# A change to a kernel

A Trainium2 kernel in raw Bass. Each change is traced through the code before it is run; then its result is given, and at the end why.

## The inputs

From the reference program:

~~~python
D_MODEL = 1024
BATCH = 1
SEQ = 2048
DEPTH = 1
D_MIX = D_MODEL
D_MLSTM = D_MIX // 2
N_MLSTM_HEADS = 4
MLSTM_HEAD_DIM = D_MLSTM // N_MLSTM_HEADS
D_CONV = D_MIX - D_MLSTM
CONV_WIDTH = 3
CHUNK = 64
FORGET_BIAS_LO = 3.0
FORGET_BIAS_HI = 6.0
N_GROUPS = 4
EXPERTS_PER_GROUP = 8
N_EXPERTS = N_GROUPS * EXPERTS_PER_GROUP
TOP_K = 2
D_FF_EXPERT = D_MODEL // 2
MOE_BLOCK = 128
RMS_EPS = 1e-6
F_OFF = 4 * D_MLSTM + N_MLSTM_HEADS
D_PROJ = 4 * D_MLSTM + 2 * N_MLSTM_HEADS + 3 * D_CONV
SPLIT_POINTS = (
    D_MLSTM,
    2 * D_MLSTM,
    3 * D_MLSTM,
    4 * D_MLSTM,
    4 * D_MLSTM + N_MLSTM_HEADS,
    4 * D_MLSTM + 2 * N_MLSTM_HEADS,
    4 * D_MLSTM + 2 * N_MLSTM_HEADS + D_CONV,
    4 * D_MLSTM + 2 * N_MLSTM_HEADS + 2 * D_CONV,
)
kernel_name = "hymba_mlstm_shortconv_hmoe_block"
_drawn_inputs = setup_inputs
def setup_inputs(seed: int = 0) -> dict:
    key = jax.random.key(seed)
    ks = jax.random.split(key, 16)
    nrm = jax.random.normal
    x = nrm(ks[0], (BATCH, SEQ, D_MODEL), jnp.float32)
    norm_mix = 1.0 + 0.02 * nrm(ks[1], (DEPTH, D_MODEL), jnp.float32)
    w_in = nrm(ks[2], (DEPTH, D_MODEL, D_PROJ), jnp.float32) * (D_MODEL ** -0.5)
    b_in = 0.01 * nrm(ks[3], (DEPTH, D_PROJ), jnp.float32)
    b_in = b_in.at[:, F_OFF:F_OFF + N_MLSTM_HEADS].add(
        jnp.linspace(FORGET_BIAS_LO, FORGET_BIAS_HI, N_MLSTM_HEADS, dtype=jnp.float32))
    conv_w = nrm(ks[4], (DEPTH, CONV_WIDTH, D_CONV), jnp.float32) * (CONV_WIDTH ** -0.5)
    w_out = nrm(ks[5], (DEPTH, D_MIX, D_MODEL), jnp.float32) * (D_MIX ** -0.5)
    norm_ffn = 1.0 + 0.02 * nrm(ks[6], (DEPTH, D_MODEL), jnp.float32)
    w_group = nrm(ks[7], (DEPTH, D_MODEL, N_GROUPS), jnp.float32) * (D_MODEL ** -0.5)
    b_group = 0.01 * nrm(ks[8], (DEPTH, N_GROUPS), jnp.float32)
    w_expert = nrm(ks[9], (DEPTH, D_MODEL, N_EXPERTS), jnp.float32) * (D_MODEL ** -0.5)
    b_expert = 0.01 * nrm(ks[10], (DEPTH, N_EXPERTS), jnp.float32)
    w_gate = nrm(ks[11], (DEPTH, N_EXPERTS, D_MODEL, D_FF_EXPERT), jnp.float32) * (D_MODEL ** -0.5)
    w_up = nrm(ks[12], (DEPTH, N_EXPERTS, D_MODEL, D_FF_EXPERT), jnp.float32) * (D_MODEL ** -0.5)
    w_down = nrm(ks[13], (DEPTH, N_EXPERTS, D_FF_EXPERT, D_MODEL), jnp.float32) * (D_FF_EXPERT ** -0.5)
    norm_final = 1.0 + 0.02 * nrm(ks[14], (D_MODEL,), jnp.float32)
    return {
        'x': x, 'norm_mix': norm_mix, 'w_in': w_in, 'b_in': b_in, 'conv_w': conv_w,
        'w_out': w_out, 'norm_ffn': norm_ffn, 'w_group': w_group, 'b_group': b_group,
        'w_expert': w_expert, 'b_expert': b_expert, 'w_gate': w_gate, 'w_up': w_up,
        'w_down': w_down, 'norm_final': norm_final,
    }
def setup_inputs(seed=0):
    import zlib
    import numpy as np
    out = dict(_drawn_inputs(seed))
    spreads = {}
    factors = {'b_group': 6.146, 'b_expert': 4.629, 'norm_final': 8.26, 'norm_ffn': 2.729}
    for name, (base, spread) in spreads.items():
        noise = np.random.default_rng([zlib.crc32(name.encode()), seed]).standard_normal(out[name].shape)
        drawn = base * np.exp(spread * noise) if base else spread * noise
        out[name] = jnp.asarray(drawn.astype(out[name].dtype))
    for name, factor in factors.items():
        out[name] = (out[name] * factor).astype(out[name].dtype)
    return out
~~~

## The kernel

This version passes the check below. Parts that the changes do not touch are left out, as marked.

~~~python
import math
from contextlib import ExitStack
import concourse.bass as bass
from concourse import mybir
P = 128
F32 = mybir.dt.float32
I32 = mybir.dt.int32
ALU = mybir.AluOpType
ACT = mybir.ActivationFunctionType
AX = mybir.AxisListType
H = 4
CW = 3
NG, EG = 4, 8
CAP = 160
EPS = 1e-6
NEG = -1e30
def build(nc, x, xT_d, w_slots, channel_d, bias_d, w_out, w_router, late_d, gfin_d, w_gu, w_dn, out):
    _, S, D = x.shape
    NE, FF = w_gu.shape[0], w_dn.shape[1] * 256
    DM = D // 2
    DH = DM // H
    KT = D // P
    NTILE = S // P
    CT = 4
    TB = CT * P
    NB = S // TB
    MT = DM // P
    FT = FF // P
    GATES = 4 * DM
    CONV = GATES + 2 * H
    WC = 256
    WG = WC + 2 * H
    SLOTS_B = 14
    E1 = DH + 1
    OVMAX = (2 * S) // CAP
    OVS = 5
    OVG = OVMAX // OVS
    R1 = CAP - P
    TQ = P // R1
    TC = D // TQ
    NR = NG + NE
    QS = float(DH) ** -0.5
    assert DH == P and OVG * OVS == OVMAX and S % TB == 0 and NG * EG == NE and S // CAP < EG * 2
    xd = x.rearrange("b s d -> (b s) d")
    od = out.rearrange("b s d -> (b s) d")
    hn2_d = nc.dram_tensor("hn2_rows", (S + CAP, D), F32, kind="Internal").ap()
# ... lines 47 to 52 stand in the diff
        def S_(name):
            if name not in sems:
                sems[name] = ctx.enter_context(nc.semaphore(name))
            return sems[name]
        def sb(name, shape, dt=F32):
            return ctx.enter_context(nc.sbuf_tensor(name, shape, dt))
        PROJ = ctx.enter_context(nc.psum_tensor("ps_proj", [P, 2, 512], F32))
        SC = ctx.enter_context(nc.psum_tensor("ps_scores", [P, 512], F32))
        RB = ctx.enter_context(nc.psum_tensor("ps_rows", [P, 512], F32))
        NUM = ctx.enter_context(nc.psum_tensor("ps_num", [P, 2, 512], F32))
        STA = ctx.enter_context(nc.psum_tensor("ps_state", [P, 2, 512], F32))
        NBANK = [SC, RB]
        NCOL = KT + 5 * MT + CW * MT + KT
        by_channel = sb("by_channel", [P, NCOL])
        gmix = by_channel[:, 0:KT]
        bcol = by_channel[:, KT:KT + 5 * MT].rearrange("p (i m) -> p i m", m=MT)
        cwc = by_channel[:, KT + 5 * MT:NCOL - KT].rearrange("p (i m) -> p i m", m=MT)
        gffn_c = by_channel[:, NCOL - KT:NCOL]
        bias = sb("bias", [P, 2 * DM + 2 * H])
        bvo = bias[:, 0:2 * DM].rearrange("p (a n) -> p a n", a=2)
        bgt = bias[:, 2 * DM:2 * DM + 2 * H]
        bvd = sb("bvd", [P, WC])
        late = sb("late", [P, D + NR])
        gffn, brt = late[:, 0:D], late[:, D:D + NR]
        wrt = sb("wrt", [P, KT, NR])
        wo = sb("wo", [P, KT, D])
        ident = sb("ident", [P, P])
# ... lines 80 to 86 stand in the diff
        st1 = sb("st1", [P, 2, 4])
        mhalf = sb("mhalf", [P, 1])
        lnq = sb("lnq", [H, 1])
        st2 = sb("st2", [P, 2, 2])
        hnT = sb("hnT", [P, KT, TB])
        ssx = sb("ssx", [P, 3, CT])
        qT = sb("qT", [P, H, TB])
        kT = sb("kT", [P, H, TB])
        vx = sb("vx", [P, CT, H, E1])
        og = sb("og", [P, CT, DM])
        gt = sb("gt", [P, CT, 2 * H])
        cc = sb("cc", [P, 2, TB])
        uu = sb("uu", [P, MT, TB + 2])
        zz = sb("zz", [P, TB])
        rdiag = zz[:].rearrange("p (t c) -> p t c", c=P)
        yT = sb("yT", [P, KT, TB])
        mp = sb("mp", [H, CT + 1])
        dm = sb("dm", [H, CT])
        dg = sb("dg", [H, 2, CT, H])
        cols = sb("cols", [P, 3 * CT * H + 2 * CT * H])
        arg = sb("arg", [P, H, P])
        wint = sb("wint", [P, H, P])
        qw = sb("qw", [P, H, P])
        kw = sb("kw", [P, H, P])
        cst = sb("cst", [P, H, E1])
# ... lines 112 to 120 stand in the diff
        wgu = [wo[:, 2 * j:2 * j + 2, :].rearrange("p a n -> p (a n)") for j in range(NWS)]
        wdh = [og[:].rearrange("p t c -> p (t c)"), vx[:].rearrange("p t h e -> p (t h e)")[:, 0:2 * D]]
        wd = [wdh[f // 2][:, (f % 2) * D:(f % 2 + 1) * D] for f in range(FT)]
        assert D == 2 * FF and FT == 4
        zero_f = sb("zero_f", [80, P])
        order = sb("order", [P, EG])
        eidx = sb("eidx", [P, NE])
        ksteps = sb("ksteps", [P, 2 * EG])
        item_n = sb("item_n", [P, OVMAX])
        SLOTS = P + TQ * R1
        slot_no = sb("slot_no", [P, SLOTS])
        JT = 2 * CT
        tokp = sb("tokp", [P, NB + 1, JT])
        rank = sb("rank", [P, NB + 1, JT])
        expert = sb("expert", [P, NB + 1, JT])
        weight = sb("weight", [P, NB + 1, JT])
        before = sb("before", [P, CT + 1, NE])
        tab = sb("tab", [2 * NE, CAP])
        tab4 = sb("tab4", [2 * NE, P])
        pad = sb("pad", [P, 2])
        jcol = sb("jcol", [P, 1])
        idx = sb("idx", [P, NE + 1], I32)
        idx4 = sb("idx4", [P, NE + 1], I32)
        wgt = sb("wgt", [P, NE + 1])
        wgt4 = sb("wgt4", [P, NE + 1])
        total = sb("total", [P, NE])
        item_e = sb("item_e", [P, OVMAX], I32)
# ... lines 148 to 154 left out
        mask_prod = arg[:].rearrange("p h t -> p (h t)")
        picks = zz[:]
        tok_w = qw[:].rearrange("p h t -> p (h t)")
        hot = [x2[j][:, 0:CT * CAP].rearrange("p (t s) -> p t s", s=CAP) for j in range(2)]
# ... lines 159 to 169 left out
        gfin = ww[1][:, 0:D]
        gfin4 = ww[1][:, D:D + TC]
# ... lines 172 to 181 left out
        KH, TH = KT // 2, TB // 2
        SPLIT = ["q", "q", "k", "k", "cc", "cx", "cb", "cc", "cx", "cb"]
# ... lines 184 to 216 left out
        def target(s, m, t):
            kind = SPLIT[s]
            if kind in ("q", "k"):
                return (qT if kind == "q" else kT)[:, 2 * (s % 2) + m, t * TH:(t + 1) * TH]
            if kind == "cx":
# ... lines 222 to 250 left out
        def ysum(p, i):
            if i == 4:
                return yT[:, 0:KH, (2 * p + 1) * P:(2 * p + 2) * P]
            flat = uu[:, i - 1, 0:TB] if p == 0 else (cc[:, 0, :], cc[:, 1, :], yn[:])[i - 1]
# ... lines 255 to 267 left out
        def v_place(i):
            buf, half = [(buf, half) for i_, buf, half in V_PARTS if i_ == i][0]
# ... lines 270 to 294 left out
        def own_instruction(eng):
            eng.sem_inc(S_("waits_done"), 1)
        block = ctx.enter_context(nc.Block())
        @block.sync
        def _(sp):
            def load_x(b, t):
                row = (b * CT + t) * P
                if not isinstance(b, int):
                    row = nc.s_assert_within(row, TB, S - P)
                sp.dma_start(xin[t][:], xd[bass.ds(row, P)]).then_inc(S_(f"x_loaded{t}"), 16)
            def load_xT(b, half):
                col = b * TB
                if not isinstance(b, int):
                    col = nc.s_assert_within(col, TB, S - TB)
                src = xT_d[4 * half * P:4 * (half + 1) * P, bass.ds(col, TB)]
# ... lines 310 to 327 left out
            with sp.Fori(0, NB) as b:
                for n in range(2, SLOTS_B):
                    if n == 6:
                        slot_free(sp, b, 4)
                        load_v(b, 1)
                        sp.wait_ge(S_("w_v_sums_stored"), 64)
                        load_v(b, 7)
                        continue
                    if n == 7:
                        slot_free(sp, b, 5)
                        load_v(b, 6)
                        load_v(b, 2)
                        for used, i in ((1, 5), (6, 3), (2, 4)):
                            sp.wait_ge(S_("v_part_done"), v_part_end(b, used))
                            own_instruction(sp)
                            load_v(b, i)
                        continue
                    slot_free(sp, b, n - 2)
                    load_w(n)
                    if n == 3:
                        with sp.If(b < 1):
                            sp.dma_start(bias[:], bias_d.partition_broadcast(P)).then_inc(S_("biases_loaded"), 16)
                            sp.dma_start(late[:], late_d.partition_broadcast(P)).then_inc(S_("consts_loaded"), 16)
                            sp.dma_start(wrt[:], w_router.rearrange("p (k n) -> p k n", k=KT)
                                         ).then_inc(S_("consts_loaded"), 16)
                            sp.dma_start(wo[:], w_out.rearrange("p (k n) -> p k n", k=KT)
                                         ).then_inc(S_("wo_loaded"), 16)
                sp.wait_ge(S_("w_out_sums_stored"), 64)
                sp.wait_ge(S_("qw_ready"), (b + 1) * CT)
                own_instruction(sp)
                for n, i in enumerate((1, 2)):
                    sp.dma_start(wsum_out[i].rearrange("p k n -> p (k n)"), wt_d[n]).then_inc(S_(f"w_out_sum_loaded{i}"), 16)
                sp.wait_ge(S_("part_done"), part_end(b, NS - 2, 3))
                own_instruction(sp)
                for t in range(2):
                    load_xres(b, t)
                sp.wait_ge(S_("update_done"), (b + 1) * CT)
                own_instruction(sp)
                sp.dma_start(vflat[:, 0:KH * 512], wt_d[2]).then_inc(S_("w_out_sum_loaded4"), 16)
                with sp.If(b < NB - 1):
                    slot_free(sp, b, SLOTS_B - 2)
                    load_w(0)
                    for t in range(CT):
                        sp.wait_ge(S_("part_done"), part_end(b, NS - 1, 4))
                        own_instruction(sp)
                        load_x(b + 1, t)
                    for half in range(2):
                        sp.wait_ge(S_("part_done"), part_end(b, NS - 1, 4))
                        own_instruction(sp)
                        load_xT(b + 1, half)
                    slot_free(sp, b, SLOTS_B - 1)
                    load_w(1)
                for t in range(2, CT):
                    sp.wait_ge(S_("out_read"), out_read(b, 0, "c11"))
                    own_instruction(sp)
                    sp.wait_ge(S_("residual_added"), b * 6 + (1 if t == 2 else 3))
                    own_instruction(sp)
                    load_xres(b, t)
            def expert_weights(e, first, k):
# ... lines 387 to 398 left out
            sp.dma_start(gfin, gfin_d.partition_broadcast(P)).then_inc(S_("gfin_loaded"), 16)
            for j in range(TQ):
                sp.dma_start(gfin4[j * R1:(j + 1) * R1], gfin_d[j * TC:(j + 1) * TC].partition_broadcast(R1)
# ... lines 402 to 412 left out
        def _(pe):
# ... lines 414 to 432 left out
            def part(b, s, i, place, new):
# ... lines 434 to 444 left out
                x_ = {1: hnT[:, 0:KH, 0:TH], 2: hnT[:, KH:KT, 0:TH], 3: hnT[:, KH:KT, TH:TB],
# ... lines 446 to 452 left out
            def out_part(b, p, i, place, new):
# ... lines 454 to 471 left out
                w_ = {1: wo[:, 0:KH, 0:512], 2: wo[:, KH:KT, 0:512], 3: wo[:, KH:KT, 512:D], 7: wo[:, 0:KH, 512:D],
# ... lines 473 to 477 left out
            def tokens_out(b, kind, s, t, slot, first):
                n = number[(kind, (s, t))]
# ... lines 480 to 487 left out
            def v_part(b, i):
# ... lines 489 to 494 left out
                x_ = {1: hnT[:, 0:KH, 0:TH], 2: hnT[:, KH:KT, 0:TH], 3: hnT[:, KH:KT, TH:TB],
# ... lines 496 to 503 left out
            def norm_rows(b):
                pe.wait_ge(S_("rdiag_ready"), b + 1)
                pe.matmul(RB[:], ones[:], zz[:], start=True, stop=True
# ... lines 507 to 511 left out
            def router_turn(b, t):
                pe.wait_ge(S_("out_read"), x2_whole(b, t))
                for half in range(2):
                    for i in range(4):
                        k = 4 * half + i
                        mm = pe.transpose(NUM[:, half, i * P:(i + 1) * P], x2[t % 2][:, k * P:(k + 1) * P], ident[:])
# ... lines 518 to 531 left out
            def route_table(r):
                pe.wait_ge(S_("hot_ready"), r)
                for i in range(JT):
                    mm = pe.matmul(RB[0:2 * NE, 0:CAP], tok_w[:, i * 2 * NE:(i + 1) * 2 * NE],
                                   hot[i // CT][:, i % CT, :], start=(i == 0), stop=(i == JT - 1))
                mm.then_inc(S_("table_done"), 1)
            def half_ranks(i):
                pe.wait_ge(S_("mask_ready"), NB + i)
                pe.matmul(RB[:, 0:TL * NE], upper[:], picks[:, 384:384 + TL * NE], start=True, stop=False)
                pe.matmul(RB[:, 0:TL * NE], ones[:], before[:, i * TL:(i + 1) * TL].rearrange("p t e -> p (t e)"),
# ... lines 542 to 553 left out
            for b in range(NB):
# ... lines 555 to 574 left out
                for j, bank in enumerate((SC, RB)):
# ... lines 576 to 581 left out
                pe.wait_ge(S_("logits_emptied"), b * CT)
                pe.wait_ge(S_("rows_a_ready"), b + 1)
                pe.wait_ge(S_("rows_exp_ready"), 2 * (b + 1))
                pe.wait_ge(S_("diag_ready"), b + 1)
                for j, r in enumerate((2, 5, 6)):
                    for c in range(CT):
                        o = (j * CT + c) * H
                        pe.transpose(STA[:, 0, o:o + H], rows[r][:, c * P:(c + 1) * P], ident[0:H, 0:H])
                o = 3 * CT * H
                pe.matmul(STA[:, 0, o:o + 2 * CT * H], ones[0:H, :], dg[:].rearrange("h a c g -> h (a c g)"),
                          start=True, stop=True).then_inc(S_("cols_done"), 1)
                conv = [RQ + 1 + 5 * c for c in range(CT)]
                def conv_products(c, g):
                    for r in (range(conv[c], conv[c] + 2), range(conv[c] + 2, conv[c] + 4),
                              range(conv[c] + 4, conv[c] + 5 if c < CT - 1 else NR_))[g]:
                        round_(b, r)
                for c in range(CT):
                    q = b * CT + c
                    cs = slice(c * P, (c + 1) * P)
                    if c == 0:
                        pe.wait_ge(S_("sums_out"), summed(b, RUN - 1, "c21"))
                        pe.wait_ge(S_("v_read"), v_read(b, "c21"))
                    pe.wait_ge(S_("state_ready"), q + 1)
                    for h in range(H):
                        mm = pe.transpose(STA[:, 1, h * P:(h + 1) * P], kT[:, h, cs], ident[:])
                    mm.then_inc(S_("kT_done"), 1)
                    if c == 0:
# ... lines 609 to 619 stand in the diff
                    if c == 0:
                        pe.wait_ge(S_("v_read"), (b + 1) * NVR)
                    pe.wait_ge(S_("probs_ready"), q + 1)
                    pe.wait_ge(S_("qw_ready"), q + 1)
                    if c == 0:
                        pe.wait_ge(S_("hn2T_ready"), b * 2 * CT)
                    else:
                        pe.wait_ge(S_("yn_ready"), q)
                    for h in range(H):
                        o = NUM[:, h // 2, (h % 2) * E1:(h % 2 + 1) * E1]
                        pe.matmul(o, arg[:, h, :], vx[:, c, h, :], start=True, stop=False)
                        mm = pe.matmul(o, qw[:, h, :], cst[:, h, :], start=False, stop=True)
                    mm.then_inc(S_("num_done"), 1)
                    pe.wait_ge(S_("kw_ready"), q + 1)
                    for h in range(H):
                        o = STA[:, h // 2, (h % 2) * E1:(h % 2 + 1) * E1]
                        mm = pe.matmul(o, kw[:, h, :], vx[:, c, h, :], start=True, stop=True)
# ... lines 637 to 642 stand in the diff
                    conv_products(c, 2)
                pe.wait_ge(S_("wo_loaded"), 16)
                pe.wait_ge(S_("consts_loaded"), 16 * NCONST)
                pe.wait_ge(S_("w_out_sums_made"), 4)
                pe.wait_ge(S_("state_ready"), (b + 1) * CT + 1)
                pe.wait_ge(S_("yT_ready"), (b + 1) * CT)
                for p in range(2):
                    if p == 1 and b < NB - 1:
                        norm_rows(b + 1)
                    for i, bank, new in OUT_PARTS:
                        out_part(b, p, i, OUT_BANK[bank], new)
                        if p == 1 and i == 1:
                            router_turn(b, 0)
                        if p == 1 and i == 7:
                            router_logits(b * CT, 0)
                        if p == 1 and i == 6:
                            router_turn(b, 1)
                        if p == 1 and i == 2:
                            router_logits(b * CT + 1, 1)
            router_turn(NB - 1, CT - 2)
            half_ranks(0)
            router_logits(NTILE - 2, CT - 2)
            router_turn(NB - 1, CT - 1)
            router_logits(NTILE - 1, CT - 1)
            pe.wait_ge(S_("table_added"), NB)
            pe.matmul(SC[:, 0:2 * NE], tab[:, 0:P], ident[0:2 * NE, 0:2 * NE], start=True, stop=False,
                      skip_group_check=True)
# ... lines 670 to 676 left out
            GU = [PROJ[:, 0, :], PROJ[:, 1, :], SC[:], RB[:]]
# ... lines 678 to 744 left out
        def _(act):
# ... lines 746 to 756 left out
                    act.activation(hn2T[:, 4 * half:4 * half + 4, :],
                                   NUM[:, half, :].rearrange("p (k t) -> p k t", k=4),
                                   ACT.Copy).then_inc(S_("hn2T_ready"), 1)
            def route_exp(r, tiles):
                ex = picks[:, 0:(NG + 1) * tiles]
                act.wait_ge(S_("route_exp_in"), r)
                act.activation(ex, ex, ACT.Exp).then_inc(S_("route_exp"), 1)
            with act.Fori(0, NB) as b:
                with act.If(b > 0):
                    router_act(b * CT - 2)
                    router_act(b * CT - 1)
                    route_exp(b, CT)
                def exp_o(s):
                    for t in range(CT):
                        sm, k_, per = emptied(number[("o", (s, t))])
                        act.wait_ge(sm, b * per + k_)
                        act.activation(og[:, t, s * WC:(s + 1) * WC], og[:, t, s * WC:(s + 1) * WC], ACT.Exp,
                                       scale=-1.0).then_inc(S_("exp_o_ready"), 1)
                exp_o(0)
                exp_o(1)
                act.wait_ge(S_("gateT_done"), 2 * b + 2)
                for i in range(2):
                    act.wait_ge(S_(f"x2_stored{i}"), 32 * b)
                    act.wait_ge(S_(f"hn2_stored{i}"), 32 * b)
                act.activation(rows[4][:, :], RB[0:H, :], ACT.Abs).then_inc(S_("soft_step"), 1)
                act.wait_ge(S_("soft_step"), 3 * b + 1)
                act.activation(rows[5][:, :], rows[4][:, :], ACT.Exp, scale=-1.0).then_inc(S_("soft_step"), 1)
# ... lines 784 to 795 stand in the diff
                    act.wait_ge(S_("kT_done"), q + 1)
                    for h in range(H):
                        i_ = act.activation(kw[:, h, :], STA[:, 1, h * P:(h + 1) * P], ACT.Copy,
                                            scale=cols[:, WCOL + c * H + h:WCOL + c * H + h + 1])
                    i_.then_inc(S_("kw_ready"), 1)
# ... lines 801 to 807 stand in the diff
                        i_ = act.activation(arg[:, h, :], arg[:, h, :], ACT.Exp, bias=cols[:, o:o + 1])
                    i_.then_inc(S_("decays_ready"), 1)
                    act.wait_ge(S_("ynT_done"), q + 1)
                    act.activation(yT[:, 0:H, c * P:(c + 1) * P], RB[:].rearrange("p (h t) -> p h t", h=H),
                                   ACT.Copy).then_inc(S_("yT_ready"), 1)
                with act.If(b < NB - 1):
                    norm_squares(b + 1)
                def squares_of(t):
                    g = b * CT + t
                    act.wait_ge(S_("out_read"), x2_whole(b, t))
                    own_instruction(act)
                    act.dma_start(x2_d[bass.ds(g * P, P)], x2[t % 2][:]).then_inc(S_(f"x2_stored{t % 2}"), 16)
                    if t >= 2:
                        act.wait_ge(S_(f"hn2_stored{t % 2}"), 16 * (2 * b + t // 2))
                    else:
                        act.wait_ge(S_(f"hn2_stored{t % 2}"), 32 * b)
                    own_instruction(act)
                    act.activation(hn2[t % 2][:], x2[t % 2][:], ACT.Square,
                                   accum_out=st1[:, t % 2, 3:4]).then_inc(S_("ss2_ready"), 1)
                def store_rows(t):
                    g = b * CT + t
                    act.wait_ge(S_("hn2_ready"), g + 1)
                    act.dma_start(hn2_d[bass.ds(g * P, P)], hn2[t % 2][:]).then_inc(S_(f"hn2_stored{t % 2}"), 16)
                squares_of(0)
                squares_of(1)
                store_rows(0)
                router_act(b * CT)
# ... lines 835 to 857 left out
            def silu(k):
                for half in range(2):
# ... lines 860 to 863 left out
                    for m in (2 * half, 2 * half + 1):
                        src = [PROJ[:, 0, :], PROJ[:, 1, :], SC[:], RB[:]][m]
                        i_ = act.activation(sgt[:, m, :], src[:, 0:CAP], ACT.Silu)
                    i_.then_inc(S_("silu_ready"), 1)
            def row_squares(k):
                act.wait_ge(S_("y_emptied"), 3 * k + 2)
                own_instruction(act)
                act.activation(squares, yr[:], ACT.Square, accum_out=ssy[:, 0:1]).then_inc(S_("ss3_ready"), 1)
                act.wait_ge(S_("y_emptied"), 3 * k + 3)
                own_instruction(act)
                act.activation(squares4, yr4, ACT.Square, accum_out=ssy[:, 2:3]).then_inc(S_("ss3_ready"), 1)
            act.wait_ge(S_("weights_ready"), 1)
            x_turned(0)
            with act.Fori(0, NE - 1) as k:
                silu(k)
                x_turned(k + 1)
                row_squares(k)
            silu(NE - 1)
            row_squares(NE - 1)
            act.wait_ge(S_("overflow_ready"), 1)
            n = act.value_load(n_over[0:1, 0:1], min_val=0, max_val=OVMAX)
            with act.Fori(0, OVG) as g:
                with act.If(g * OVS < n):
                    with act.Fori(0, OVS) as j:
                        i = g * OVS + j + NE
                        x_turned(i)
                        silu(i)
                        row_squares(i)
        @block.gpsimd
        def _(pool):
            pool.sem_inc(S_("rs2_ready"), 1)
            m = S_("mask_step")
            pool.memset(ident[:], 0.0).then_inc(m, 1)
# ... lines 897 to 903 stand in the diff
            pool.memset(vx[:, :, :, DH:E1], 1.0).then_inc(m, 1)
# ... lines 905 to 921 stand in the diff
                pool.iota(tile[:, :], pattern=[[step, tile.shape[1]]], base=base, channel_multiplier=0,
                          allow_small_or_imprecise_dtypes=True).then_inc(rc, 1)
            for j in range(1, TQ):
                pool.iota(slot_no[:, P + j * R1:P + (j + 1) * R1], pattern=[[1, R1]], base=P, channel_multiplier=0,
                          allow_small_or_imprecise_dtypes=True).then_inc(rc, 1)
            for j in range(2):
                pool.iota(tokp[:, :, j * CT:(j + 1) * CT], pattern=[[TB, NB + 1], [P, CT]], base=1 - TB,
                          channel_multiplier=1, allow_small_or_imprecise_dtypes=True).then_inc(rc, 1)
            pool.iota(pad[:, 0:1], pattern=[[0, 1]], base=S + 1, channel_multiplier=1,
                      allow_small_or_imprecise_dtypes=True).then_inc(rc, 1)
            pool.memset(zero_f[:], 0.0).then_inc(rc, 1)
            pool.memset(tab[:], 0.0).then_inc(rc, 1)
            pool.memset(before[:], 0.0).then_inc(rc, 1)
            pool.memset(over_pad, 0.0).then_inc(rc, 1)
            pool.wait_ge(rc, 12 + TQ - 1)
            pool.iota(over_pad[:, :, 0:1], pattern=[[1, CAP], [0, 1]], base=S, channel_multiplier=0,
                      allow_small_or_imprecise_dtypes=True).then_inc(rc, 1)
            for j in range(TQ):
                pool.wait_ge(rc, 12 + TQ + j)
                pool.memset(jcol[j * R1:(j + 1) * R1], j).then_inc(rc, 1)
            pool.wait_ge(rc, NRC)
            def norm_scales(b):
                pool.wait_ge(S_("ss_ready"), (b + 1) * CT)
                own_instruction(pool)
                pool.tensor_scalar(ssx[:, 1, :], ssx[:, 0, :], 1.0 / D, EPS, ALU.mult, ALU.add
                                   ).then_inc(S_("ms_ready"), 1)
                pool.wait_ge(S_("ms_ready"), b + 1)
# ... lines 949 to 978 left out
            def w_out_sums():
# ... lines 980 to 996 left out
                for j in range(2):
                    t4 = xres[j][:]
                    i_ = pool.tensor_tensor(quarters(t4), b21[:, 2 * j:2 * j + 2, :], quarters(t2)[:, 2 * j:2 * j + 2, :],
                                            ALU.subtract)
                i_.then_inc(made, 1)
                pool.wait_ge(made, 4)
                for j in range(2):
                    store(2, xres[j][:], slice(j * D, (j + 1) * D))
# ... lines 1005 to 1023 left out
            def clear_spare_rows():
                for rows_d in (hn2_d, x2_d):
                    pool.dma_start(rows_d[S:S + CAP].rearrange("(p r) d -> p (r d)", p=80).rearrange("p (a c) -> p a c", c=P),
                                   zero_f[:].unsqueeze(1).broadcast_to([80, 2 * D // P, P])
# ... lines 1028 to 1031 left out
            with pool.Fori(0, NB) as b:
# ... lines 1033 to 1047 left out
                for t in range(CT):
# ... lines 1049 to 1051 left out
                    pool.tensor_scalar(st2[:, t % 2, 0:1], st1[:, t % 2, 3:4], 1.0 / D, EPS, ALU.mult,
# ... lines 1053 to 1085 left out
            def rows_out(k, col):
                def inverse_rms(j):
                    own_instruction(pool)
                    pool.tensor_scalar(rsy[:, 0, j:j + 1], ssy[:, j:j + 1], 1.0 / D, EPS, ALU.mult, ALU.add
# ... lines 1090 to 1184 left out
        def _(dve):
            def norm_diagonals(b):
                dve.wait_ge(S_("rs_ready"), b + 1)
                for t in range(CT):
                    i_ = dve.tensor_scalar(rdiag[:, t, :], ident[:], ssx[:, 2, t:t + 1], None, ALU.mult)
                i_.then_inc(S_("rdiag_ready"), 1)
            def norm_scaled(b, half):
                dve.wait_ge(S_("norm_rows_done"), b + 1)
                dve.wait_ge(S_(f"xT_loaded{half}"), 16 * (b + 1))
                for k in range(4 * half, 4 * half + 4):
                    dve.scalar_tensor_tensor(out=hnT[:, k, :], in0=hnT[:, k, :], scalar=gmix[:, k:k + 1], in1=RB[:],
# ... lines 1196 to 1201 left out
            def x_sums(b, which):
                b11, b12 = hnT[:, 0:KH, 0:TH], hnT[:, 0:KH, TH:TB]
                b21, b22 = hnT[:, KH:KT, 0:TH], hnT[:, KH:KT, TH:TB]
# ... lines 1205 to 1233 left out
            class Route:
# ... lines 1235 to 1286 left out
                def masks(self):
                    T = self.T
                    for j, oh in enumerate((self.oh1, self.oh2)):
                        i_ = dve.tensor_tensor(self.mk[:, j].rearrange("p t (g e) -> p t g e", g=NG),
                                               oh.unsqueeze(2).broadcast_to([P, T, NG, EG]),
                                               self.ohg.unsqueeze(3).broadcast_to([P, T, NG, EG]), ALU.mult)
                    self.then(i_)
# ... lines 1294 to 1324 left out
                def one_hot(self):
                    for j in range(2):
                        h_ = self.hots[j]
                        w = list(h_.shape)
                        i_ = dve.tensor_tensor(h_, slot_no[:, 0:w[2]].unsqueeze(1).broadcast_to(w),
                                               self.kept(rank)[:, j].unsqueeze(2).broadcast_to(w), ALU.is_equal)
                        if j == 0 and self.T == TL:
                            i_.then_inc(S_("first_hot_ready"), 1)
                    self.then(i_)
                    dve.sem_inc(S_("hot_ready"), 1)
            def route_added(r):
                dve.wait_ge(S_("table_done"), r)
                dve.tensor_tensor(tab[:], tab[:], RB[0:2 * NE, 0:CAP], ALU.add).then_inc(S_("table_added"), 1)
# ... lines 1338 to 1344 left out
            with dve.Fori(0, NB) as b:
# ... lines 1346 to 1486 left out
                dve.scalar_tensor_tensor(out=rows[7][:, :], in0=RB[0:H, :], scalar=0.0, in1=rows[6][:, :],
# ... lines 1488 to 1490 left out
                dve.tensor_tensor_scan(rows[0][:, :], cmask[:], rows[7][:, :], 0.0, ALU.mult, ALU.add
                                       ).then_inc(step, 1)
                dve.tensor_tensor_scan(rows[1][:, :], rows[7][:, :], SC[0:H, :], mp[:, 0:1], ALU.add, ALU.max
# ... lines 1494 to 1496 left out
                dve.tensor_tensor(rows[2][:, :], SC[0:H, :], rows[0][:, :], ALU.subtract
                                  ).then_inc(S_("rows_a_ready"), 1)
                dve.tensor_tensor(rows[3][:, :], rows[0][:, :], rows[1][:, :], ALU.subtract
                                  ).then_inc(S_("rows_m_ready"), 1)
                v_reads(("u4", "c22"))
                r3 = rows[3][:, :].rearrange("h (c t) -> h c t", c=CT)
                m3 = rows[1][:, :].rearrange("h (c t) -> h c t", c=CT)
# ... lines 1504 to 1510 left out
                dve.tensor_tensor(rows[4][:, :].rearrange("h (c t) -> h c t", c=CT),
                                  rows[2][:, :].rearrange("h (c t) -> h c t", c=CT),
# ... lines 1513 to 1525 left out
                dve.tensor_copy(cols[:], STA[:, 0, 0:5 * CT * H]).then_inc(S_("cols_ready"), 1)
                dve.wait_ge(S_("cols_ready"), b + 1)
                dve.tensor_copy(uu[:, :, 0:2], uu[:, :, TB:TB + 2]).then_inc(S_("halo_ready"), 1)
                dve.wait_ge(S_("halo_ready"), b + 1)
                EM, DC = 2 * CT * H, 3 * CT * H
                def gate_u(m):
                    s = RUN + 1 + 3 * (m // 2)
                    dve.wait_ge(S_("sums_out"), summed(b, s, "c21" if m % 2 else "c12"))
                    dve.tensor_tensor(uu[:, m, 2:TB + 2], uu[:, m, 2:TB + 2], cc[:, m % 2, :], ALU.mult
                                      ).then_inc(S_("u_ready"), 1)
                def taps(m):
                    z = S_("conv_step")
                    v = 3 * (b * MT + m)
                    y = yT[:, MT + m, :]
                    dve.wait_ge(S_("u_ready"), b * MT + m + 1)
                    dve.tensor_scalar(y, uu[:, m, 0:TB], cwc[:, 0, m:m + 1], None, ALU.mult).then_inc(z, 1)
                    for j in (1, 2):
                        dve.wait_ge(z, v + j)
                        dve.scalar_tensor_tensor(out=y, in0=uu[:, m, j:TB + j], scalar=cwc[:, j, m:m + 1],
                                                 in1=y, op0=ALU.mult, op1=ALU.add).then_inc(z, 1)
                def gated(m):
                    s = RUN + 2 + 3 * (m // 2)
                    y = yT[:, MT + m, :]
                    dve.wait_ge(S_("conv_step"), 3 * (b * MT + m) + 3)
                    dve.wait_ge(S_("sums_out"), summed(b, s, "c21" if m % 2 else "c12"))
                    dve.tensor_tensor(y, y, cc[:, m % 2, :], ALU.mult).then_inc(S_("conv_ready"), 1)
                sums(RQ)
# ... lines 1553 to 1565 stand in the diff
                    sums(at)
                    if c == 1:
                        gate_u(0)
                    sums(at + 1)
                    if c == 1:
                        gate_u(1)
                    if c == 3:
                        gate_u(2)
                        gate_u(3)
                    dve.wait_ge(S_("num_done"), q + 1)
                    nv = NUM[:, :, 0:2 * E1].rearrange("p a (h e) -> p a h e", h=2)
                    d = S_("den_step")
                    dv = nv[:, :, :, DH:E1].rearrange("p a h o -> p a (h o)")
                    d0 = den[:, 0, :].rearrange("p (a h) -> p a h", a=2)
                    em = cols[:, EM + c * H:EM + (c + 1) * H].rearrange("p (a h) -> p a h", a=2)
                    dve.scalar_tensor_tensor(out=d0, in0=dv, scalar=-1.0, in1=em, op0=ALU.mult, op1=ALU.max
                                             ).then_inc(d, 1)
                    dve.wait_ge(d, 3 * q + 1)
                    dve.tensor_tensor(d0, dv, d0, ALU.max).then_inc(d, 1)
                    dve.wait_ge(d, 3 * q + 2)
                    dve.reciprocal(den[:, 1, :], den[:, 0, :]).then_inc(d, 1)
                    dve.wait_ge(d, 3 * q + 3)
                    dve.wait_ge(S_("og_step"), b * 4 * CT + 4 * c + 4)
                    if c > 0:
                        dve.wait_ge(S_("ynT_done"), q)
                    else:
                        dve.wait_ge(S_("over_cleared"), 16)
                    for h in range(H):
                        i_ = dve.scalar_tensor_tensor(out=yn[:, h * P:(h + 1) * P],
                                                      in0=nv[:, h // 2, h % 2, 0:DH], scalar=den[:, 1, h:h + 1],
                                                      in1=og[:, c, h * P:(h + 1) * P], op0=ALU.mult, op1=ALU.mult)
                    i_.then_inc(S_("yn_ready"), 1)
                    dve.wait_ge(S_("update_done"), q + 1)
                    dve.wait_ge(S_("state_ready"), q + 1)
                    for h in range(H):
                        o = DC + c * H + h
                        i_ = dve.scalar_tensor_tensor(out=cst[:, h, :], in0=cst[:, h, :], scalar=cols[:, o:o + 1],
                                                      in1=STA[:, h // 2, (h % 2) * E1:(h % 2 + 1) * E1],
                                                      op0=ALU.mult, op1=ALU.add)
                    i_.then_inc(S_("state_ready"), 1)
# ... lines 1606 to 1624 left out
                with dve.If(b < 1):
                    for k in range(KT):
                        i_ = dve.tensor_scalar(wrt[:, k, :], wrt[:, k, :], gffn_c[:, k:k + 1], None, ALU.mult)
                    i_.then_inc(S_("wrt_ready"), 1)
# ... lines 1629 to 1643 left out
                def out_reads(p, names):
                    c11, c12, c21, c22 = [x2[m][:, h * 512:(h + 1) * 512] for m in range(2) for h in range(2)]
# ... lines 1646 to 1703 left out
                def normed_rows(t):
# ... lines 1705 to 1710 left out
                    dve.scalar_tensor_tensor(out=hn2[t % 2][:], in0=x2[t % 2][:], scalar=st2[:, t % 2, 1:2],
                                             in1=gffn, op0=ALU.mult, op1=ALU.mult).then_inc(S_("hn2_ready"), 1)
                early = Route(NB, 0, TL, 0, [hot_half[0][:, j] for j in range(2)], RB)
                dve.wait_ge(S_("conv_ready"), (b + 1) * MT)
                own_instruction(dve)
                dve.wait_ge(S_("yT_ready"), (b + 1) * CT)
# ... lines 1717 to 1774 left out
            last = Route(NB, TL, TL, 2 * TL, [hot_half[1][:, j] for j in range(2)], RB)
# ... lines 1776 to 1842 left out
            def hidden(k):
                for half in range(2):
                    dve.wait_ge(S_("silu_ready"), 2 * k + half + 1)
                    for m in (2 * half, 2 * half + 1):
                        src = [PROJ[:, 0, :], PROJ[:, 1, :], SC[:], RB[:]][m]
                        i_ = dve.tensor_tensor(hT[:, m, :], sgt[:, m, :], src[:, CAP:2 * CAP], ALU.mult)
                    i_.then_inc(S_("hid_ready"), 1)
            def rows_finished(k, col):
# ... lines 1851 to 1873 left out
                for j in range(TQ):
                    i_ = dve.tensor_copy(parts[:, j:j + 1], ssy[j * R1:(j + 1) * R1, 2:3])
                i_.then_inc(ts, 1)
# ... lines 1877 to 1881 left out
                for j in range(TQ):
                    i_ = dve.tensor_copy(ssy[j * R1:(j + 1) * R1, 1:2], parts[:, TQ:TQ + 1])
                i_.then_inc(S_("tail_sums_ready"), 1)
# ... lines 1885 to 1900 left out
def _packed(i):
    import numpy as np
    P = 128
# ... lines 1904 to 1913 left out
    cols = [0, wc, dm, dm + wc, 3 * dm, 3 * dm + wc, 2 * dm, 2 * dm + wc]
    for s in range(2):
        cols += [conv + dm + s * wc, conv + 2 * dm + s * wc, conv + s * wc]
    w_slots = np.zeros((len(cols), P, d // P * (wc + h2)), np.float32)
    for n, c in enumerate(cols):
# ... lines 1919 to 1923 left out
    rows = [i["norm_mix"][0]] + [b_in[c:c + dm] for c in (0, dm, conv, conv + dm, conv + 2 * dm)] + list(conv_w) + [i["norm_ffn"][0]]
    return {
        "x": x, "xT": x[0].T, "w_slots": w_slots,
        "channel": np.concatenate(rows).reshape(-1, P).T,
        "bias": b_in[2 * dm:gates + h2], "w_out": by_partition(i["w_out"][0]),
# ... lines 1929 to 1933 left out
def kernel(**inputs):
# ... lines 1935 to 1939 left out
    for name, a in _packed({k: np.asarray(v) for k, v in inputs.items()}).items():
        a = np.ascontiguousarray(a)
        arrays[f"in_{name}"] = a
        args.append(nc.dram_tensor(f"in_{name}", a.shape, mybir.dt.from_np(a.dtype), kind="ExternalInput").ap())
    b, s, d = inputs["x"].shape
    out = nc.dram_tensor("out_rows", (b, s + CAP, d), F32, kind="ExternalOutput").ap()
# ... lines 1946 to 1948 left out
~~~

## The check

Each version is built for the chip and then run in the instruction-level simulator with its race detector on. The run must end, and the outputs must be finite and agree with the reference within bounds. A version can fail by a data race, a semaphore race, a deadlock, NaN or inf, wrong values, a read of memory that it has not written, or a refusal by the build. The simulator fills memory that was never written with NaN and refuses most reads of bytes that still belong to an earlier tile. The race detector takes semaphore waits and drains, with what follows from them, as order. Queue order serves between TensorE's matmuls and transposes, except in the row-tile case below; on another engine it does not order a compute instruction's write after an earlier compute instruction's read, whatever the distance. It also counts as data races, when nothing orders them, two engines on one PSUM bank and 32-partition quadrant, reads included; two matmuls from different row tiles of one tiling mode into one bank and quadrant; and two Pool instructions in which different Q7 cores both read or both write the same 16 partitions, the cores being counted from each operand's start partition. A wait on an engine's compute instruction covers its earlier compute instructions. Most reads of SBUF or PSUM bytes last written under another tensor's name are refused, padding included.

## Change 1, to the kernel above

~~~diff
--- before.py
+++ after.py
@@ -47,6 +47,7 @@
     x2_d = nc.dram_tensor("x2_rows", (S + CAP, D), F32, kind="Internal").ap()
     wt_d = nc.dram_tensor("w_out_sums", (3, P, KT // 2 * 512), F32, kind="Internal").ap()
     wv_d = nc.dram_tensor("w_v_sums", (4, P, KT // 2 * WC), F32, kind="Internal").ap()
+    row3_d = nc.dram_tensor("gate_rows", (H * TB,), F32, kind="Internal").ap()
     over_d = nc.dram_tensor("over_slots", (OVMAX * CAP + P, 2), F32, kind="Internal").ap()
     with ExitStack() as ctx:
         sems = {}
@@ -80,7 +81,6 @@
         cneg = sb("cneg", [P, P])
         upper = sb("upper", [P, P])
         ones = sb("ones", [P, P])
-        sel = sb("sel", [H, H, P])
         cmask = sb("cmask", [H, TB])
         ww = [sb(f"ww{i}", [P, KT * WG]) for i in range(2)]
         xin = [sb(f"xin{i}", [P, D]) for i in range(CT)]
@@ -112,9 +112,12 @@
         den = sb("den", [P, 2, H])
         yn = sb("yn", [P, DM])
         xres = [sb(f"xres{i}", [P, D]) for i in range(2)]
-        x2 = [sb(f"x2_{i}", [P, D]) for i in range(2)]
+        x2_pair = sb("x2", [P, 2, D])
+        x2 = [x2_pair[:, i, :] for i in range(2)]
         hn2 = [sb(f"hn2_{i}", [P, D]) for i in range(2)]
         rows = [buf[0:H, j * TB:(j + 1) * TB] for buf in (*x2, *hn2) for j in range(2)]
+        rows[2] = rows[7]
+        row3 = x2_pair[:].rearrange("p i (h t) -> p (i h) t", t=TB)
         hn2T = sb("hn2T", [P, KT, P])
         lg = sb("lg", [P, CT, NR])
         NWS = KT // 2
@@ -609,11 +612,8 @@
                         pe.wait_ge(S_("rows_exp_ready"), 2 * (b + 1))
                     else:
                         pe.wait_ge(S_("probs_ready"), q)
-                        pe.wait_ge(S_("yT_ready"), q)
                     for h in range(H):
                         mm = pe.matmul(SC[:, h * P:(h + 1) * P], kT[:, h, cs], qT[:, h, cs], start=True, stop=True)
-                    for h in range(H):
-                        mm = pe.matmul(RB[:, h * P:(h + 1) * P], sel[:, h, :], rows[3][:, cs], start=True, stop=True)
                     mm.then_inc(S_("scores_done"), 1)
                     conv_products(c, 0)
                     pe.wait_ge(S_("ones_ready"), b + 1)
@@ -637,6 +637,8 @@
                     mm.then_inc(S_("update_done"), 1)
                     conv_products(c, 1)
                     pe.wait_ge(S_("yn_ready"), q + 1)
+                    if c > 0:
+                        pe.wait_ge(S_("yT_ready"), q)
                     for h in range(H):
                         mm = pe.transpose(RB[:, h * P:(h + 1) * P], yn[:, h * P:(h + 1) * P], ident[:])
                     mm.then_inc(S_("ynT_done"), 1)
@@ -784,12 +786,18 @@
                 act.wait_ge(S_("soft_step"), 3 * b + 2)
                 act.activation(rows[6][:, :], rows[5][:, :], ACT.Ln, bias=1.0).then_inc(S_("soft_step"), 1)
                 act.wait_ge(S_("rows_m_ready"), b + 1)
+                act.dma_start(row3_d.rearrange("(h t) -> h t", h=H), rows[3][:, :]).then_inc(S_("row_stored"), 16)
                 act.activation(rows[6][:, :], rows[1][:, :], ACT.Exp, scale=-1.0, bias=lnq[:]).then_inc(S_("rows_exp_ready"), 1)
                 act.wait_ge(S_("dm_ready"), b + 1)
                 act.activation(dm[:], dm[:], ACT.Exp).then_inc(S_("decay_ready"), 1)
                 act.wait_ge(S_("rows_w_ready"), b + 1)
+                act.wait_ge(S_("rows_exp_ready"), 2 * b + 1)
+                act.wait_ge(S_("row_stored"), 16 * (b + 1))
+                act.dma_start(x2_pair[:].rearrange("p i n -> p (i n)"), row3_d.partition_broadcast(P)
+                              ).then_inc(S_("row_spread"), 16)
                 act.activation(rows[5][:, :], rows[4][:, :], ACT.Exp).then_inc(S_("rows_exp_ready"), 1)
                 act.wait_ge(S_("cols_ready"), b + 1)
+                act.wait_ge(S_("row_spread"), 16 * (b + 1))
                 WCOL, ACOL, MCOL = CT * H, 0, 4 * CT * H
                 for c in range(CT):
                     q = b * CT + c
@@ -801,7 +809,8 @@
                     act.wait_ge(S_("arg_ready"), q + 1)
                     for h in range(H):
                         o = MCOL + c * H + h
-                        i_ = act.activation(wint[:, h, :], RB[:, h * P:(h + 1) * P], ACT.Exp, bias=cols[:, o:o + 1])
+                        i_ = act.activation(wint[:, h, :], row3[:, h, c * P:(c + 1) * P], ACT.Exp,
+                                            bias=cols[:, o:o + 1])
                     i_.then_inc(S_("wint_ready"), 1)
                     for h in range(H):
                         o = ACOL + c * H + h
@@ -897,7 +906,6 @@
             pool.memset(cneg[:], 0.0).then_inc(m, 1)
             pool.memset(upper[:], 1.0).then_inc(m, 1)
             pool.memset(ones[:], 1.0).then_inc(m, 1)
-            pool.memset(sel[:], 0.0).then_inc(m, 1)
             pool.memset(cmask[:], 1.0).then_inc(m, 1)
             pool.memset(uu[:], 0.0).then_inc(m, 1)
             pool.memset(cst[:], 0.0).then_inc(m, 1)
@@ -905,17 +913,15 @@
             pool.memset(mp[:], 0.0).then_inc(m, 1)
             pool.memset(mhalf[:], -0.5).then_inc(m, 1)
             pool.memset(lnq[:], -math.log(QS)).then_inc(m, 1)
-            pool.wait_ge(m, 12)
+            pool.wait_ge(m, 11)
             pool.affine_select(out=ident[:], in_=ident[:], compare_op=ALU.not_equal, fill=1.0, base=0,
                                pattern=[[-1, P]], channel_multiplier=1).then_inc(m, 1)
             pool.affine_select(out=cneg[:], in_=cneg[:], compare_op=ALU.is_ge, fill=NEG, base=0,
                                pattern=[[1, P]], channel_multiplier=-1).then_inc(m, 1)
             pool.affine_select(out=upper[:], in_=upper[:], compare_op=ALU.is_gt, fill=0.0, base=0,
                                pattern=[[1, P]], channel_multiplier=-1).then_inc(m, 1)
-            pool.affine_select(out=sel[:], in_=sel[:], compare_op=ALU.not_equal, fill=1.0, base=0,
-                               pattern=[[-1, H], [0, P]], channel_multiplier=1).then_inc(m, 1)
             pool.memset(cmask[:].rearrange("h (c t) -> h c t", c=CT)[:, :, 0:1], 0.0).then_inc(m, 1)
-            pool.wait_ge(m, 17)
+            pool.wait_ge(m, 15)
             pool.sem_inc(S_("masks_ready"), 1)
             rc = S_("route_consts")
             for tile, step, base in ((order, -1, EG), (eidx, 1, 0), (ksteps, CAP, CAP), (item_n, 1, 0), (slot_no[:, 0:CAP], 1, 0)):
@@ -1553,13 +1559,15 @@
                 for c in range(CT):
                     q = b * CT + c
                     cs = slice(c * P, (c + 1) * P)
-                    dve.wait_ge(S_("scores_done"), q + 1)
-                    dve.tensor_tensor(arg[:], RB[:].rearrange("p (h t) -> p h t", h=H),
+                    if c == 0:
+                        dve.wait_ge(S_("row_spread"), 16 * (b + 1))
+                    dve.tensor_tensor(arg[:], row3[:, :, cs],
                                       cneg[:].unsqueeze(1).broadcast_to([P, H, P]), ALU.add
                                       ).then_inc(S_("arg_ready"), 1)
                     dve.wait_ge(S_("wint_ready"), q + 1)
                     dve.tensor_tensor(qw[:], qT[:, :, cs], wint[:], ALU.mult).then_inc(S_("qw_ready"), 1)
                     dve.wait_ge(S_("decays_ready"), q + 1)
+                    dve.wait_ge(S_("scores_done"), q + 1)
                     dve.tensor_tensor(arg[:], SC[:].rearrange("p (h t) -> p h t", h=H), arg[:], ALU.mult
                                       ).then_inc(S_("probs_ready"), 1)
                     at = RQ + 1 + 5 * c
~~~

### Trace

1. The diff, in order:
 - `row3_d`: a DRAM vector of 2048 floats.
 - `sel`: removed.
 - `x2`: the two tensors become slices of one `x2_pair` [128, 2, 1024]. `rows[2]` becomes `rows[7]`. `row3` is `x2_pair` seen as [128, 4, 512].
 - PE: the `sel` matmuls into RB go, and `yT_ready >= q` moves to just before the `yn` transposes.
 - ACT: it stores `rows[3]`, spreads it over `x2_pair`, and reads `row3` for `wint`. New semaphores are `row_stored` and `row_spread`.
 - Pool: the counts of `m` change from 12 and 17 to 11 and 15.
 - DVE: `arg` comes from `row3`, and the wait for `scores_done` moves below `qw_ready`.

2. Pool counts. One memset leaves the first group, so 12 becomes 11. After it stand three `affine_select` and one memset: 11 + 4 = 15. The wait can be met exactly.

3. Shapes. `rows[3]` is `x2[1][0:4, 512:1024]`, which is [4, 512]. The store writes head h at h*512. The broadcast puts 2048 floats on each of 128 partitions, and `row3[:, h, t]` reads h*512 + t. The old product with `sel` gave the same value. The operands of `arg` and `wint` are fp32 SBUF, legal for DVE and ACT. Space falls by `sel`, 2 KiB per partition.

4. Does `rows[2] = rows[7]` destroy an input? Both scans read `rows[7]`, then DVE writes `SC - rows[0]` there. The `rows[3]` instruction reads `rows[1]`, the second scan's output, and no wait stands between the `rows[2]` and `rows[3]` instructions. Lines 1494 to 1496 are left out. The `rows[1]` dependency of the passing `rows[3]` calls for a wait before that adjacent pair, and such a wait covers the second scan's read of `rows[7]` as well. ACT's later writes are to `rows[6]` and `rows[5]`, other halves. PE transposes rows 2, 5 and 6, all now in `hn2`, before `cols_done`.

5. Does the spread overwrite live rows? It fills `rows[0]`, `rows[1]`, the old `rows[2]` and `rows[3]`. ACT first waits `rows_w_ready >= b+1`, which covers the DVE instructions up to `rows[4]`. `rows_exp_ready >= 2b+1` covers ACT's own read of `rows[1]`: for b=0 the value is 1, for b=3 it is 7. `row_stored >= 16(b+1)` covers the store's read of `rows[3]` and its DRAM write. Lines 1513 to 1525 are left out, so a later reader there cannot be excluded.

6. Older users of all 128 partitions of `x2`. ACT has waited `x2_stored` and `hn2_stored` at 32*b and has emptied the turned tiles through `router_act(b * CT - 1)`. `hot` also lies in `x2`; PE reads it for `table_done`, and DVE reads the result out of RB before the gates use RB. DVE's write of `rows[0]` already had to come after those matmuls. Nothing new opens here.

7. When does `row3` end? At c=3 DVE waits `wint_ready`, which ACT increments after waiting `arg_ready`. DVE's later writes of `x2` therefore follow both the ACT and the DVE reads. The next block's store to `row3_d` follows ACT's wait on `row_spread`.

8. RB without the old matmuls. At c=0 the first write in the chunk loop is the `yn` transpose, after `yn_ready`; the earlier DVE and ACT reads lie behind `rows_a_ready`. At c=1 to 3 PE waits `yT_ready >= q` first, so ACT's copy of the last chunk is out. SC is rewritten only after `probs_ready >= q`, and DVE still waits `scores_done >= q+1` before reading SC.

9. What else did the old position of the `scores_done` wait order? Before, DVE waited for it ahead of `arg`, so `qw_ready = q+1` meant that PE had finished `pe.matmul(SC[:, ...], kT[:, h, cs], qT[:, h, cs], ...)`. Now `qw` needs only `wint_ready`, and that needs `arg_ready`, which needs `row_spread`. ACT also waits `kT_done >= q+1` at that chunk, but PE increments it on the transposes, before the scores matmuls. A trailing matmul is not covered by an earlier one's semaphore.

10. Who uses `qw_ready` as a release? PE uses it for `num`, where `probs_ready` covers the scores. SP does: `sp.wait_ge(S_("qw_ready"), (b + 1) * CT)`, then two DMAs into `wsum_out[1]` and `wsum_out[2]` from `wt_d`. For b=0 the value is 4. Where do they land? The definition is left out. The DMAs flatten "p k n", and each source is KT // 2 * 512 = 2048 floats per partition. `qT` and `kT` are each [P, 4, 512], exactly 2048 floats. Chunk 3's `qw` is the last DVE read of `qT`, which is what this wait would be chosen for. `wt_d[2]` is loaded separately into `vflat` after `update_done`, in the same pattern of waiting for the last user. Targets in `qT` and `kT` are thus strongly indicated, though not printed.

11. Does another wait of SP cover PE's chunk 3 scores? `w_out_sums_stored` concerns Pool's stores in the first block. The last `slot_free(sp, b, n - 2)` is for slot 11, the first slot of the second conv group. The six conv slots are spread over about 20 rounds, so the fourth ends near round 14, in chunk 2 and before `conv_products(3, 0)`. Such a wait ends before PE reaches the scores of q=3. `part_done` at `NS - 2` and `update_done` are waited for only after the two loads. No printed chain remains from that matmul to the loads.

12. Concretely for b=0: PE finishes the q=3 transposes; ACT makes `kw` and, from `row3`, `wint`; DVE makes `qw`, so `qw_ready` is 4; SP issues the load over `qT` or `kT` while the four q=3 scores matmuls may still read columns 384 to 511. The Trainium skill's DMA page says that the engines do not wait on semaphores once the issuing sequencer has dispatched, so nothing later holds these writes back. Cycles were also looked for: the spread depends on no PE work of the chunk loop, and PE's moved wait needs only chunk q-1's copy, so the order stays acyclic.

13. Weighing. Counts, shapes, `row3` lifetime and the DRAM round trip close. The displaced `scores_done` wait removes the order between PE's last read of `qT` and `kT` and the loads released by `qw_ready`. Its one uncertainty is the hidden placement of `wsum_out`. The forecast is a data race, in the first block at chunk 3.

Verdict before the run: it fails with a data race (chance of passing: 17 in 100).

### Result

The version failed with a data race.

~~~text
RaceCondition: Single-core race (core 0)
WRITE(qT) without proper synchronization with prior op READ(qT) which is PE instruction #455, but this WRITE is only synchronized with PE instructions through #454. The current op is SDMA packets on HWDGE queue of SP (qSPDynamicHW) engines 0,1,2,3,4,5,6,7,8,9,10,11,12,13,14,15 (#29 on engine 0).
Prior Instruction I-1105 :  PE Matmult wait:S[probs_ready]>=3 out=[dt.float32@ps_scores_set:[[512, 128], [1, 128]]] in=[dt.float32@qT_set+384:[[2048, 128], [1, 128]], dt.float32@kT_set+384:[[2048, 128], [1, 128]]] start_tensor_calc=True stop_tensor_calc=True tile_size=(128, 128) tile_position=(0, 0) 
Current Instruction I-152 :  SP DMACopy out=[dt.float32@qT_set:[[2048, 128], [1, 2048]]] in=[dt.float32@w_out_sums_set:[[2048, 128], [1, 2048]]] queue=qSPDynamicHW mode=Copy oob_is_err=True cce_op=AluOpType.bypass single_packet=False ant_dge_precooked=True  update:S[w_out_sum_loaded1]+=16
~~~

## Trying a fix

Steps 9 to 12 found this fault. PE #455 is a scores matmul of q=3, reading columns from 384 of `qT` and `kT`; SP's copy, counted on `w_out_sum_loaded1`, overwrites `qT` with PE ordered only through #454. SP must wait for a DVE instruction that follows `scores_done`.

~~~diff
--- before.py
+++ after.py
@@ -357,5 +357,5 @@
                                          ).then_inc(S_("wo_loaded"), 16)
                 sp.wait_ge(S_("w_out_sums_stored"), 64)
-                sp.wait_ge(S_("qw_ready"), (b + 1) * CT)
+                sp.wait_ge(S_("probs_ready"), (b + 1) * CT)
                 own_instruction(sp)
                 for n, i in enumerate((1, 2)):
~~~

`probs_ready` at (b + 1) * CT follows DVE's wait for all four scores matmuls of chunk 3, and covers DVE's earlier `qw` read of `qT`. DVE alone increments `probs_ready`, once per chunk, so the count is safe. The sums are needed only after the chunk loop, so no cycle forms. Main risk: a second fault hidden in later blocks, where the reused `x2_pair` meets left-out readers. Chance of passing: 83 in 100.

The patched version passed the check.

The run confirms that the patched version passes the check; it was not run on a chip. The patch cures the fault and keeps the whole change; the loads now start only after chunk 3's product into `arg`. "SP must wait for a DVE instruction" is too strong: PE's `scores_done`, beside `qw_ready`, orders them too. "needed only after the chunk loop" rests on left-out lines of `out_part`.

## Why change 1 failed

The checker takes semaphore waits and drains, with what follows from them, as order: SP's DMA write needs such a chain from PE's earlier read. Before the change, DVE waited for `scores_done` ahead of `arg`, so the last `qw_ready` of a block also stood for PE's reads.

The hazard is real on a chip: the DMA engines run independently of PE, and the Trainium skill's DMA page leaves ordering to waits on the issuing sequencer. If the load wins, the scores use overwritten `qT`. Whether it would win in practice was not run.

The trace in hindsight. The forecast was right, and by the real cause. Step 9 decided it, and step 10 tied it to SP's release; both hold.

Step 10 inferred the targets from the matching 2048 floats. The message confirms `qT` for the first load but does not show where the second lands, so `kT` stays an inference. Step 11's "near round 14" was an estimate over left-out round tables; the message bears out its conclusion that no other wait covers the read. Steps 4, 5 and 6 rested partly on left-out lines. The patched version keeps the row reuse and the DRAM spread and passes in the simulator.

To carry over. When a wait is moved below an increment on the same engine, list every waiter of that increment on other engines, direct or through further semaphores, DMA issuers among them, and check whether any relied on it to imply the moved wait.
